# A change to a kernel

A Trainium2 kernel in Tile for eight cores. Each change is traced through the code before it is run; then its result is given, and at the end why.

## The inputs

From the reference program:

~~~python
D_MODEL = 1024
BATCH = 1
SEQ = 256
DEPTH = 2
PLE_DIM = 256
D_FF = 2752
M_HEADS = 4
M_HEAD_DIM = 256
M_WIDTH = M_HEADS * M_HEAD_DIM
M_CHUNK = 64
CONV_K = 4
A_Q_HEADS = 16
A_KV_HEADS = 4
A_HEAD_DIM = 64
A_GROUP = A_Q_HEADS // A_KV_HEADS
A_WIDTH = A_Q_HEADS * A_HEAD_DIM
A_KV_WIDTH = A_KV_HEADS * A_HEAD_DIM
WINDOW = 128
A_BLOCK = 128
EPS = 1e-6
N_IN = 4 * M_WIDTH + 2 * M_HEADS + A_WIDTH + 2 * A_KV_WIDTH + 2 * D_MODEL
kernel_name = "hybrid_mlstm_swa_macaron_ple"
_drawn_inputs = setup_float32
def setup_float32(seed: int = 0) -> dict:
    key = jax.random.key(0)
    ks = jax.random.split(key, 32)
    def w(k, fan_in, fan_out, scale=1.0):
        return jax.random.normal(k, (DEPTH, fan_in, fan_out), jnp.float32) * (scale * fan_in ** -0.5)
    def gain(k, n):
        return 1.0 + 0.05 * jax.random.normal(k, (DEPTH, n), jnp.float32)
    f_bias = jnp.linspace(3.0, 6.0, M_HEADS, dtype=jnp.float32)[None, :] + 0.1 * jax.random.normal(ks[10], (DEPTH, M_HEADS), jnp.float32)
    return {
        "x": jax.random.normal(ks[0], (BATCH, SEQ, D_MODEL), jnp.float32),
        "p": jax.random.normal(ks[1], (DEPTH, BATCH, SEQ, PLE_DIM), jnp.float32),
        "ffn1_norm": gain(ks[2], D_MODEL),
        "ffn1_w_gate": w(ks[3], D_MODEL, D_FF),
        "ffn1_w_up": w(ks[4], D_MODEL, D_FF),
        "ffn1_w_down": w(ks[5], D_FF, D_MODEL, 0.5),
        "mix_norm": gain(ks[6], D_MODEL),
        "w_in": w(ks[7], D_MODEL, N_IN),
        "m_conv_w": jax.random.normal(ks[8], (DEPTH, CONV_K, 2 * M_WIDTH), jnp.float32) * (CONV_K ** -0.5),
        "m_conv_b": 0.02 * jax.random.normal(ks[9], (DEPTH, 2 * M_WIDTH), jnp.float32),
        "m_igate_b": 0.1 * jax.random.normal(ks[11], (DEPTH, M_HEADS), jnp.float32),
        "m_fgate_b": f_bias,
        "m_out_norm": gain(ks[12], M_WIDTH),
        "a_q_norm": gain(ks[13], A_HEAD_DIM),
        "a_k_norm": gain(ks[14], A_HEAD_DIM),
        "a_sinks": 0.5 * jax.random.normal(ks[15], (DEPTH, A_Q_HEADS), jnp.float32),
        "w_branch_m": w(ks[16], M_WIDTH, D_MODEL),
        "w_branch_a": w(ks[17], A_WIDTH, D_MODEL),
        "w_out": w(ks[18], D_MODEL, D_MODEL, 0.5),
        "ffn2_norm": gain(ks[19], D_MODEL),
        "ffn2_w_gate": w(ks[20], D_MODEL, D_FF),
        "ffn2_w_up": w(ks[21], D_MODEL, D_FF),
        "ffn2_w_down": w(ks[22], D_FF, D_MODEL, 0.5),
        "ple_norm": gain(ks[23], D_MODEL),
        "ple_gate_w": w(ks[24], D_MODEL, D_MODEL),
        "ple_proj_w": w(ks[25], PLE_DIM, D_MODEL, 0.5),
    }
def setup_float32(seed=0):
    import zlib
    import numpy as np
    out = dict(_drawn_inputs(seed))
    spreads = {}
    factors = {'ffn1_norm': 3.786,
     'mix_norm': 3.174,
     'm_conv_b': 46.192,
     'm_igate_b': 200.0,
     'm_out_norm': 5.676,
     'a_q_norm': 8.0,
     'a_k_norm': 8.0,
     'a_sinks': 56.852,
     'ffn2_norm': 4.157,
     'ple_norm': 37.663}
    for name, (base, spread) in spreads.items():
        noise = np.random.default_rng([zlib.crc32(name.encode()), seed]).standard_normal(out[name].shape)
        drawn = base * np.exp(spread * noise) if base else spread * noise
        out[name] = __import__('jax').numpy.asarray(drawn.astype(out[name].dtype))
    for name, factor in factors.items():
        out[name] = (out[name] * factor).astype(out[name].dtype)
    return out
def setup_inputs():
    return {k: jnp.asarray(v).astype(jnp.bfloat16) for k, v in setup_float32(0).items()}
~~~

## The kernel

This version passes the check below.

~~~python
import math
import concourse.bass as bass
from concourse import mybir
BF = mybir.dt.bfloat16
HF = mybir.dt.float16
F32 = mybir.dt.float32
AF = mybir.ActivationFunctionType
ALU = mybir.AluOpType
AX = mybir.AxisListType
GROUP = [list(range(8))]
ALL = ("core_a", "core_b", "hbm")
PAIR = ("core_a", "core_b")
P = 128
T = 256
KC = 8
EPS = 1e-6
HALF = (slice(0, 128), slice(128, 256))
def input_shard_spec():
    return {
        "ffn1_w_gate": (None, None, ALL),
        "ffn1_w_up": (None, None, ALL),
        "ffn1_w_down": (None, ALL, None),
        "mix_norm": (None, ALL),
        "m_igate_b": (None, PAIR),
        "m_fgate_b": (None, PAIR),
        "m_out_norm": (None, ALL),
        "a_sinks": (None, ALL),
        "w_branch_m": (None, None, ALL),
        "w_branch_a": (None, None, ALL),
        "w_out": (None, None, ALL),
        "ffn2_norm": (None, ALL),
        "ffn2_w_gate": (None, None, ALL),
        "ffn2_w_up": (None, None, ALL),
        "ffn2_w_down": (None, ALL, None),
        "ple_norm": (None, ALL),
        "ple_gate_w": (None, None, ALL),
        "ple_proj_w": (None, None, ALL),
    }
def kernel(tc, ins, outs):
    nc = tc.nc
    pid = nc.sync.partition_id()
    head = nc.sync.snap(pid // 2)
    with (
        tc.sbuf_pool(name="const", bufs=1) as cp,
        tc.sbuf_pool(name="wts", bufs=1) as wp,
        tc.sbuf_pool(name="exch", bufs=1) as xp,
        tc.sbuf_pool(name="work", bufs=2) as kp,
        tc.psum_pool(name="ps", bufs=1) as pp,
    ):
        Kernel(tc, nc, ins, outs, pid, head, cp, wp, xp, kp, pp).run()
class Kernel:
    def __init__(self, tc, nc, ins, outs, pid, head, cp, wp, xp, kp, pp):
        self.tc, self.nc, self.ins, self.outs = tc, nc, ins, outs
        self.pid, self.head = pid, head
        self.cp, self.wp, self.xp, self.kp, self.pp = cp, wp, xp, kp, pp
    def const(self, name, shape, dt):
        return self.cp.tile(shape, dt, name=name, tag=name)
    def work(self, name, shape, dt, bufs=2):
        if name in ("it", "ft", "ab", "lf", "nm"):
            return self.kp.tile(shape, dt, name=name, tag="rowf", bufs=3)
        if name in ("am", "d2", "hm", "ma", "mm", "tp", "pls", "gz"):
            return self.kp.tile(shape, dt, name=name, tag="f32", bufs=4)
        if name in ("hb", "ho"):
            return self.kp.tile(shape, dt, name=name, tag={"hb": "hg", "ho": "sq"}[name], bufs=2)
        if name in ("aqk", "ar", "tg", "asq", "qn", "act", "hmb", "ha", "mg", "e2"):
            bufs = 1
        return self.kp.tile(shape, dt, name=name, tag=name, bufs=bufs)
    def psA(self, name, dt=F32, shape=None):
        return self.pp.tile(shape or [P, 512], dt, name=name, tag="A", bufs=4)
    def psB(self, name, dt=F32, shape=None):
        return self.pp.tile(shape or [P, 512], dt, name=name, tag="B", bufs=3)
    def psS(self, name, dt=F32, shape=None):
        return self.pp.tile(shape or [P, 512], dt, name=name, tag="S", bufs=1)
    def run(self):
        nc, tc = self.nc, self.tc
        self.h = self.const("hres", [P, T], F32)
        self.last = None
        mine = nc.tensor.partition_id()
        self.mate = nc.tensor.snap(nc.s_assert_within(mine // 2 * 4 + 1 - mine, 0, 7, skip_runtime_bounds_check_because="the index with its lowest bit flipped stays below 8"))
        self.load_x()
        self.plan()
        self.need("f1", 0)
        self.need("f1d", 0)
        self.early_params()
        for n in ("qk", "aqk", "if"):
            self.need("mix" + n, 0)
        self.late_params()
        self.consts()
        self.pend = []
        self.sem_i = self.hi = self.ai = 0
        self.shared = {}
        with tc.collective(replica_groups=GROUP, shared_outs=self.exchange_tiles(), sems=60) as cc:
            self.cc = cc
            eng = mybir.EngineType
            guard = tc.manual_schedule(engines={eng.PE, eng.Activation, eng.DVE, eng.Pool})
            guard.__enter__()
            self.pool_params()
            self.first_input()
            self.masks()
            for L in range(2):
                self.ffn(L, "f1", 2 + L)
                self.mix(L, 4 + L)
                self.ffn(L, "f2", 6 + L)
                self.ple(L, 1 if L == 0 else None)
            guard.__exit__(None, None, None)
    def table(self, name):
        self.nc.scalar.preload_act_table_set({"silu": "silu_and_others", "ln": "natural_log_exp_and_others"}[name])
    def mm(self, *a, **k):
        self.last = self.nc.tensor.matmul(*a, **k)
        return self.last
    def warm(self, n):
        if n <= 0:
            return
        pw = self.psS("wm")
        for _ in range(n):
            self.nc.tensor.matmul(pw[:], self.wz[:, 0:P], self.wz[:], start=True, stop=True)
    def emit(self, gate):
        key, cost, fn = self.queue.pop(0)
        d = fn()
        if gate is not None:
            self.tc.add_manual_dep(d.ins, gate.ins.name, mybir.DependencyInfo(mybir.DependencyClass.Sync, mybir.DependencyReason.DATA), reason="weight load pacing")
        return cost
    def pump(self, us, gate=None):
        self.credit = min(self.credit + us, 6.0)
        while self.queue and self.credit > 0.5 * self.queue[0][1]:
            self.credit -= self.emit(gate or self.last)
    def need(self, nm, L):
        while any(q[0] == (nm, L) for q in self.queue):
            self.emit(self.last)
        return self.W[{"mix": "mix", "pps": "ple", "f1d": "f1", "f2d": "f2"}.get(nm[:3], nm), L]
    def plan(self):
        nc, ins = self.nc, self.ins
        pid, head = self.pid, self.head
        self.W, self.queue, self.credit = {}, [], 0.0
        W = self.W
        def lazy(key, name, shape, bufs=2):
            def get():
                d = W.setdefault(key, {})
                if name not in d:
                    d[name] = self.wtile(name, shape, bufs)
                return d[name]
            return get
        def add(key, cost, out, src):
            self.queue.append((key, cost, lambda: nc.sync.dma_start(out=out(), in_=src())))
        def ffn(L, nm, key):
            key = (key, L)
            wg, wu, wd = lazy(key, "wg", [P, KC, 344]), lazy(key, "wu", [P, KC, 344]), lazy(key, "wd", [P, 3, 1024])
            for t, n in ((wg, "_w_gate"), (wu, "_w_up")):
                for k in (0, 4):
                    add(key, 1.0, lambda t=t, k=k: t()[:, k : k + 4, :], lambda n=n, k=k: ins[nm + n][L].rearrange("(k p) f -> p k f", p=P)[:, k : k + 4, :])
            d = ins[nm + "_w_down"]
            kd = (key[0] + "d", L)
            for m in range(2):
                add(kd, 0.75, lambda m=m: wd()[:, m, :], lambda m=m: d[L, m * P : (m + 1) * P, :])
            add(kd, 0.5, lambda: wd()[0:88, 2, :], lambda: d[L, 256:344, :])
        def mix(L):
            key = ("mix", L)
            win = ins["w_in"]
            def sub(n):
                return ("mix" + n, L)
            def sl(s, t, c0, off, n, cost, ks=(0, 8)):
                add(sub(s), cost, lambda: t()[:, ks[0] : ks[1], c0 : c0 + n], lambda: win[L, :, bass.ds(off, n)].rearrange("(k p) f -> p k f", p=P)[:, ks[0] : ks[1], :])
            qk = lazy(key, "wqk", [P, KC, 256])
            for o in range(2):
                sl("qk", qk, o * P, pid * P + o * 1024, P, 1.4)
            aqk = lazy(key, "waqk", [P, KC, 256])
            sl("aqk", aqk, 0, pid * P + 4104, P, 1.4)
            t = lazy(key, "wifr", [P, KC, 8])
            add(sub("if"), 0.45, lambda: t()[:], lambda: win[L, :, 4096:4104].rearrange("(k p) f -> p k f", p=P))
            g = lazy(key, "wgt", [P, KC, 384])
            sl("aqj", aqk, 128, head * 64 + 5128, 64, 0.8)
            for k in (0, 4):
                sl("o", g, 0, pid * P + 3072, P, 0.7, (k, k + 4))
            v = lazy(key, "wv", [P, KC, 320])
            sl("v", v, 0, pid * P + 2048, P, 1.4)
            sl("v", v, 128, head * 512 + 2176 - pid * P, P, 1.4)
            sl("v", v, 256, head * 64 + 5384, 64, 0.8)
            b = lazy(key, "wb", [P, 3, KC, P])
            half = ((0, 4), (4, 8))
            def br(o, n):
                for k, e in half:
                    add(sub("b"), 0.73, lambda k=k, e=e: b()[:, o, k:e], lambda k=k, e=e: ins[n][L].rearrange("(k p) f -> p k f", p=P)[:, k:e, :])
            for ks in half:
                sl("g", g, 256, pid * P + 6664, P, 0.73, ks)
            for ks in half:
                sl("g", g, 128, pid * P + 5640, P, 0.73, ks)
            br(0, "w_branch_m")
            br(1, "w_branch_a")
            br(2, "w_out")
        def ple(L):
            key = ("ple", L)
            wg, wp, pn = lazy(key, "wpg", [P, KC, P]), lazy(key, "wpp", [P, 2, P]), lazy(key, "pn", [P, 2, T])
            kp = ("pps", L)
            add(kp, 0.4, lambda: pn()[:], lambda: ins["p"][L, 0].rearrange("(a p) f -> p a f", p=P))
            add(kp, 0.4, lambda: wp()[:], lambda: ins["ple_proj_w"][L].rearrange("(k p) f -> p k f", p=P))
            return lambda: add(key, 1.4, lambda: wg()[:], lambda: ins["ple_gate_w"][L].rearrange("(k p) f -> p k f", p=P))
        for L in range(2):
            ffn(L, "ffn1", "f1")
            mix(L)
            rest = ple(L)
            ffn(L, "ffn2", "f2")
            rest()
    def share(self, L, name, shape, dt, init=None, bufs=1):
        key = (L, name)
        if key not in self.shared:
            t = self.work(name, shape, dt, bufs=bufs)
            if init is not None:
                init(t)
            self.shared[key] = t
        return self.shared[key]
    def consts(self):
        nc = self.nc
        self.identf = self.const("identf", [P, P], F32)
        self.wz = self.const("wz", [P, 512], BF)
        nc.vector.memset(self.wz[:], 0.0)
        self.ident = self.const("ident", [P, P], BF)
        nc.gpsimd.memset(self.ident[:], 1.0)
        nc.gpsimd.affine_select(self.ident[:], self.ident[:], pattern=[[-1, P]], compare_op=ALU.is_equal, fill=0.0, base=0, channel_multiplier=1)
        nc.vector.tensor_copy(self.identf[:], self.ident[:])
        self.identh = self.const("identh", [P, P], HF)
        nc.vector.tensor_copy(self.identh[:], self.ident[:])
        self.ones = self.const("ones", [P, P], BF)
        nc.vector.memset(self.ones[:], 1.0)
        self.inv_d = self.const("inv_d", [8, 1], BF)
        nc.vector.memset(self.inv_d[:], 1.0 / 1024)
        self.blk = self.const("blk", [P, P], BF)
        nc.vector.memset(self.blk[:], 0.0)
        nc.vector.memset(self.blk[0:64, 0:64], 1.0 / 64)
        nc.vector.memset(self.blk[64:128, 64:128], 1.0 / 64)
        self.nhalf = self.const("nhalf", [P, 2], F32)
        nc.vector.memset(self.nhalf[:], -0.5)
        self.epsc = self.const("epsc", [P, 1], F32)
        nc.vector.memset(self.epsc[:], EPS)
        self.inv8 = self.const("inv8", [8, P], BF)
        nc.vector.memset(self.inv8[:], 1.0 / 1024)
        self.eps8 = self.const("eps8", [8, P], BF)
        nc.vector.memset(self.eps8[:], EPS / 1024)
        self.eps2 = self.const("eps2", [P, 1], F32)
        nc.vector.memset(self.eps2[:], EPS * EPS)
        self.lneps = self.const("lneps", [1, 1], F32)
        nc.vector.memset(self.lneps[:], math.log(EPS))
        self.onerow = self.const("onerow", [1, T], F32)
        nc.vector.memset(self.onerow[:], 1.0)
        self.rcm = self.const("rcm", [33, T], F32)
        nc.vector.memset(self.rcm[:], 0.0)
        nc.vector.memset(self.rcm[32:33, :], -1.0)
        self.rgo = self.const("rgo", [33, T], F32)
        nc.vector.memset(self.rgo[:], 0.0)
        nc.vector.memset(self.rgo[0:1, :], 1.0)
        self.onerowb = self.const("onerowb", [1, P], BF)
        nc.vector.memset(self.onerowb[:], 1.0)
    def masks(self):
        nc = self.nc
        self.maskT = self.const("maskT", [P, P], BF)
        nc.gpsimd.memset(self.maskT[:], 0.0)
        nc.gpsimd.affine_select(self.maskT[:], self.maskT[:], pattern=[[1, P]], compare_op=ALU.is_ge, fill=-1e30, base=0, channel_multiplier=-1)
        self.maskA = self.const("maskA", [P, 2, P], BF)
        nc.gpsimd.memset(self.maskA[:], 0.0)
        nc.gpsimd.affine_select(self.maskA[:, 0, :], self.maskA[:, 0, :], pattern=[[1, P]], compare_op=ALU.is_gt, fill=-1e30, base=0, channel_multiplier=-1)
        nc.gpsimd.affine_select(self.maskA[:, 1, :], self.maskA[:, 1, :], pattern=[[-1, P]], compare_op=ALU.is_ge, fill=-1e30, base=0, channel_multiplier=1)
    def exchange_tiles(self):
        xp = self.xp
        n = 3
        self.hT = [xp.tile([P, KC, T], HF, name=f"hT{i}", tag=f"hT{i}") for i in range(n)]
        self.st = [xp.tile([8, T], BF, name=f"st{i}", tag=f"st{i}") for i in range(n)]
        self.a2a = [xp.tile([P, KC, T], HF, name=f"a2a{i}", tag=f"a2a{i}") for i in range(2)]
        self.hmG = xp.tile([P, KC, T], HF, name="hmG", tag="hmG")
        self.haG = xp.tile([P, KC, T], HF, name="haG", tag="haG")
        self.mgG = xp.tile([P, KC, T], HF, name="mgG", tag="mgG")
        self.qkG = xp.tile([P, 8, 2, T], HF, name="qkG", tag="qkG")
        self.outG = xp.tile([P, 2, KC, P], BF, name="outG", tag="outG")
        return [t[:] for t in [*self.hT, *self.st, *self.a2a, self.hmG, self.haG, self.mgG, self.qkG, self.outG]]
    def sem(self):
        s = self.cc.sems[self.sem_i]
        self.sem_i += 1
        return s
    def gather(self, dst, src, pat="R p f -> S p R f", **kw):
        s = self.sem()
        kw = kw or {"repeat": pat}
        inc = self.cc.remote_dma_broadcast_einops(dst, src, remote_sem=s, **kw)
        self.cc.wait_inc(s, inc, acquire=[dst])
    def load_x(self):
        nc = self.nc
        x = self.ins["x"]
        self.xa = self.kp.tile([P, 2, 1024], BF, name="xa", tag="dn", bufs=1)
        for a in range(2):
            nc.sync.dma_start(out=self.xa[:, a, :], in_=x[0, a * P : (a + 1) * P, :])
        self.xo = self.const("xo", [P, 2, P], BF)
        self.prow = self.const("prow", [10, P], BF)
        self.frow = self.const("frow", [8, P], BF)
        ins = self.ins
        nc.scalar.dma_start(out=self.frow[:], in_=ins["ffn1_norm"][0].rearrange("(k p) -> k p", p=P))
        self.crow = self.const("crow", [10, 2 * P], BF)
    def pool_params(self):
        nc, ins = self.nc, self.ins
        for i, n in enumerate(("mix_norm", "ffn2_norm", "ple_norm", "m_out_norm")):
            nc.gpsimd.dma_start(out=self.prow[2 + 2 * i : 4 + 2 * i, :], in_=ins[n][:, :])
        self.arow = self.const("arow", [4, P], BF)
        for i, n in enumerate(("a_q_norm", "a_k_norm")):
            nc.gpsimd.dma_start(out=self.arow[2 * i : 2 * i + 2, 0:64], in_=ins[n][:, :])
        self.sinkb = self.const("sink_b", [P, 4], BF)
        nc.gpsimd.dma_start(out=self.sinkb[:], in_=ins["a_sinks"][:, :].flatten()[None, :].to_broadcast([P, 4]))
        self.gbb = self.const("gb_b", [1, 4], BF)
        nc.gpsimd.dma_start(out=self.gbb[:, 0:2], in_=ins["m_igate_b"][:, :].rearrange("l o -> o l"))
        nc.gpsimd.dma_start(out=self.gbb[:, 2:4], in_=ins["m_fgate_b"][:, :].rearrange("l o -> o l"))
    def early_params(self):
        nc, ins = self.nc, self.ins
        nc.sync.dma_start(out=self.prow[0:2, :], in_=ins["ffn1_norm"][:, bass.ds(self.pid * P, P)])
        nc.sync.dma_start(out=self.xo[:], in_=ins["x"][0, :, bass.ds(self.pid * P, P)].rearrange("(a p) f -> p a f", p=P))
    def late_params(self):
        nc, ins = self.nc, self.ins
        for o in range(2):
            nc.sync.dma_start(out=self.crow[0:8, o * P : (o + 1) * P], in_=ins["m_conv_w"][:, :, bass.ds(self.pid * P + o * 1024, P)].rearrange("l j c -> (l j) c"))
            nc.sync.dma_start(out=self.crow[8:10, o * P : (o + 1) * P], in_=ins["m_conv_b"][:, bass.ds(self.pid * P + o * 1024, P)])
    def first_input(self):
        nc = self.nc
        xT = self.xT = self.hT[2]
        self.warm(7)
        self.gf = self.const("gf", [P, 8], F32)
        pw = self.psS("pgf", BF, [P, 8])
        nc.tensor.transpose(pw[:], self.frow[:], self.ident[0:8, 0:8])
        nc.vector.tensor_copy(self.gf[:], pw[:])
        self.xms = self.const("xms", [P, 2], F32)
        self.table("silu")
        junk = self.kp.tile([P, 1024], BF, name="junk", tag="sc", bufs=2)
        for a in range(2):
            nc.scalar.activation(junk[:], self.xa[:, a, :], AF.Square, scale=1.0 / 32, accum_out=self.xms[:, a : a + 1])
        for half in range(2):
            pt = self.psA("xtp", BF, [P, 4, T])
            for a in range(2):
                for k in range(4):
                    kk = half * 4 + k
                    nc.tensor.transpose(pt[:, k, a * P : (a + 1) * P], self.xa[:, a, kk * P : (kk + 1) * P], self.ident[:])
            for k in range(4):
                kk = half * 4 + k
                if kk in (4, 6):
                    nc.scalar.activation(xT[:, kk, :], pt[:, k, :], AF.Copy, scale=self.gf[:, kk : kk + 1])
                else:
                    nc.vector.tensor_scalar(xT[:, kk, :], pt[:, k, :], self.gf[:, kk : kk + 1], None, ALU.mult)
    def params_a(self):
        nc = self.nc
        pw = self.psB("pgp", BF, [P, 16])
        nc.tensor.transpose(pw[:, 0:10], self.prow[:], self.ident[0:10, 0:10])
        pt = self.psB("pt", BF, [P, T])
        for a in range(2):
            nc.tensor.transpose(pt[:, a * P : (a + 1) * P], self.xo[:, a, :], self.ident[:])
        self.gp = self.const("gp", [P, 10], F32)
        nc.vector.tensor_copy(self.gp[:], pw[:, 0:10])
        nc.vector.tensor_copy(self.h[:], pt[:])
        self.gph = self.const("gph", [P, 8], F32)
        nc.vector.tensor_scalar(self.gph[:], self.gp[:, 0:8], 0.5, None, ALU.mult)
        self.g_mo = self.const("g_mo", [P, 2], F32)
        nc.vector.tensor_scalar(self.g_mo[:], self.gp[:, 8:10], 0.5, None, ALU.mult)
    def params_b(self):
        nc = self.nc
        pc = self.psA("pcw", BF, [P, 2, 16])
        for i in range(2):
            nc.tensor.transpose(pc[:, i, 0:10], self.crow[:, i * P : (i + 1) * P], self.ident[0:10, 0:10])
        self.cwp = self.const("cwp", [P, 2, 10], F32)
        nc.vector.tensor_copy(self.cwp[:], pc[:, :, 0:10])
    def params_c(self):
        nc = self.nc
        pw = self.psS("pga", BF, [P, 16])
        nc.tensor.transpose(pw[:, 10:14], self.arow[:], self.ident[0:4, 0:4])
        self.ga = self.const("ga", [P, 4], F32)
        nc.vector.tensor_copy(self.ga[:], pw[:, 10:14])
    def pool_consts(self):
        nc = self.nc
        nc.gpsimd.tensor_copy(self.arow[:, 64:128], self.arow[:, 0:64])
        self.sink = self.const("sink", [P, 4], F32)
        nc.gpsimd.tensor_copy(self.sink[:], self.sinkb[:])
        self.nsink = self.const("nsink", [P, 4], F32)
        nc.gpsimd.tensor_scalar(self.nsink[:], self.sink[:], -1.0, None, ALU.mult)
        self.gb = self.const("gb", [1, 4], F32)
        nc.gpsimd.tensor_copy(self.gb[:], self.gbb[:])
    def conv_diag(self, L):
        nc = self.nc
        dg = self.wp.tile([P, 2, 4, P], BF, name="dg", tag="dg", bufs=1)
        for i in range(2):
            for j in range(4):
                nc.vector.tensor_scalar(dg[:, i, j, :], self.ident[:], self.cwp[:, i, 4 * L + j : 4 * L + j + 1], None, ALU.mult)
        return dg
    def wtile(self, name, shape, bufs):
        return self.wp.tile(shape, BF, name=name, tag=name, bufs=bufs)
    def pre_h(self, gi):
        if gi is None:
            return None
        hgp = self.work("hgp", [P, T], F32, bufs=1)
        self.nc.vector.tensor_scalar(hgp[:], self.h[:], self.gp[:, gi : gi + 1], None, ALU.mult)
        return hgp
    def send_h(self, x, src, hgp, gi):
        nc = self.nc
        ts = HALF[x]
        i = self.hi % 3
        hg = self.work("hg", [P, P], HF)
        self.hg = nc.vector.scalar_tensor_tensor(hg[:], src, self.gph[:, gi : gi + 1], hgp[:, ts], ALU.mult, ALU.add)
        self.gather(self.hT[i][:, :, ts], hg[:])
        nc.vector.scalar_tensor_tensor(self.h[:, ts], src, 0.5, self.h[:, ts], ALU.mult, ALU.add)
        sq = self.work("sq", [P, P], BF)
        nc.scalar.activation(sq[:], self.h[:, ts], AF.Square)
        self.hi += x
        return sq, i
    def send_st(self, x, sq):
        nc = self.nc
        ts = HALF[x]
        sq, i = sq
        ps = self.psS("pst", F32, [1, P])
        nc.tensor.matmul(ps[:], self.ones[:, 0:1], sq[:], start=True, stop=True)
        row = self.work("row", [1, P], BF)
        nc.scalar.activation(row[:], ps[:], AF.Copy)
        self.gather(self.st[i][:, ts], row[:], pat="R p f -> S (R p) f")
    def defer(self, x, sq):
        self.pend.append((x, sq))
    def flush(self):
        for x, sq in self.pend:
            self.send_st(x, sq)
        self.pend = []
    def recv(self):
        i = (self.hi - 1) % 3
        return self.hT[i], self.st[i]
    def rstd_col(self, x, st, k=1.0):
        nc = self.nc
        rcol = self.work("rcol", [P, 1], F32, bufs=4)
        vc = self.work("vc", [P, 1], F32)
        if st is None:
            nc.vector.tensor_scalar(vc[:], self.xms[:, x : x + 1], EPS, None, ALU.add)
        else:
            ps = self.psA("pcol", F32, [P, 1])
            self.mm(ps[:], st[:, HALF[x]], self.inv_d[:], start=True, stop=True)
            nc.vector.tensor_scalar(vc[:], ps[:], k, k * EPS, ALU.mult, ALU.add)
        nc.gpsimd.tensor_tensor(rcol[:], vc[:], self.nhalf[:, 0:1], ALU.pow)
        return rcol
    def ffn(self, L, nm, gnext):
        nc = self.nc
        w = self.need(nm, L)
        wg, wu = w["wg"], w["wu"]
        if (nm, L) == ("f1", 0):
            hT, st = self.xT, None
        else:
            hT, st = self.recv()
        a2a = self.a2a[self.ai % 2]
        self.ai += 1
        act = self.work("act", [P, 3, T], HF)
        def proj(wt, x, tag, pump):
            ps = (self.psB if wt is wg else self.psA)(tag, F32, [P, 344])
            for k in range(KC):
                self.mm(ps[:], hT[:, k, HALF[x]], wt[:, k, :], start=(k == 0), stop=(k == 7))
                if k == 3:
                    if x == 0:
                        self.flush()
                    if (nm, L) != ("f1", 0):
                        self.pump(pump)
            return ps
        def glu(pg, pu, rcol):
            sg = self.work("sg", [P, 344], HF)
            nc.scalar.activation(sg[:], pg[:], AF.Silu, scale=rcol[:])
            at = self.work("t1", [P, 344], HF)
            nc.vector.scalar_tensor_tensor(at[:], pu[:], rcol[:], sg[:], ALU.mult, ALU.mult)
            return at
        def turn(x, at):
            ts = HALF[x]
            pt = self.psB("ptr", HF, [P, 3, P])
            for m in range(3):
                mw = 128 if m < 2 else 88
                nc.tensor.transpose(pt[0:mw, m, :], at[:, m * P : m * P + mw], self.identh[:])
            nc.vector.tensor_copy(act[:, 0:2, ts], pt[:, 0:2, :])
            nc.scalar.activation(act[0:88, 2, ts], pt[0:88, 2, :], AF.Copy)
        if nm == "f2":
            self.pump(2.1)
        pg0 = proj(wg, 0, "pgg", 2.1 if nm == "f1" else 0.0)
        r0 = self.rstd_col(0, st)
        pu0 = proj(wu, 0, "pgu", 2.0)
        a0 = glu(pg0, pu0, r0)
        pg1 = proj(wg, 1, "pgg", 2.0)
        r1 = self.rstd_col(1, st)
        turn(0, a0)
        pu1 = proj(wu, 1, "pgu", 1.6)
        a1 = glu(pg1, pu1, r1)
        dn = self.work("dn", [P, 2, KC, P], HF, 1)
        wd = self.need(nm + "d", L)["wd"]
        if (nm, L) == ("f1", 0):
            self.pool_consts()
        for x in range(2):
            ts = HALF[x]
            pd = [self.psA(f"pd{i}", F32, [P, 4, P]) for i in range(2)]
            for m in range(3):
                mw = 128 if m < 2 else 88
                for c in range(KC):
                    self.mm(pd[c // 4][:, c % 4, :], wd[0:mw, m, c * P : (c + 1) * P], act[0:mw, m, ts], start=(m == 0 and c % 4 == 0), stop=(m == 2), skip_group_check=True)
                if x == 0 and m == 1:
                    turn(1, a1)
            nc.vector.tensor_copy(dn[:, x, 0:4, :], pd[0][:])
            ev = nc.scalar.activation(dn[:, x, 4:8, :], pd[1][:], AF.Copy)
            self.gather(a2a[:, :, ts], dn[:, x], rearrange="R p S f -> S p R f")
            if (nm, L) == ("f1", 0):
                self.credit = 0.0
                self.pump(0.7, ev)
                if x == 1:
                    self.params_a()
        hgp = self.pre_h(gnext)
        self.warm(2)
        self.hop("po", lambda x, k: (self.ident[:], a2a[:, k, HALF[x]]), hgp, gnext, pump=0.7 if (nm, L) == ("f1", 0) else 0.0)
    def hop(self, name, operands, hgp, gnext, late=False, pump=0.0):
        sq, sq0 = None, None
        for x in range(2):
            po = self.psB(name, F32, [P, P])
            for k in range(KC):
                lhs, rhs = operands(x, k)
                self.mm(po[:], lhs, rhs, start=(k == 0), stop=(k == 7))
            sq = self.send_h(x, po[:], hgp, gnext)
            if x == 0:
                sq0 = sq
                if pump:
                    self.pump(pump, self.hg)
            if x == late:
                self.warm(3 if x == 0 else 0)
                self.send_st(0, sq0)
        self.defer(1, sq)
    def prep_mix(self, L):
        nc = self.nc
        self.need("mixif", L)
        self.need("mixaqk", L)
        w = self.need("mixaqj", L)
        head = nc.gpsimd.snap(nc.gpsimd.partition_id() // 2)
        nc.gpsimd.memset(w["waqk"][:, :, 192:256], 0.0)
        for i in range(2):
            nc.gpsimd.tensor_copy(w["waqk"][:, :, 192 + 32 * i : 193 + 32 * i], w["wifr"][:, :, bass.ds(head + 4 * i, 1)])
    def mix(self, L, gnext):
        nc = self.nc
        hT, st = self.recv()
        w = self.need("mixaqk", L)
        Ls = slice(L, L + 1)
        W = lambda n, s, d, b=2: self.work(n, s, d, bufs=b)
        z = W("z", [P, 2, T + 3], HF, 1)
        nc.vector.memset(z[:, :, 0:3], 0.0)
        qk = W("qkT", [P, 2, T], HF, 1)
        v = W("vv", [P, 2, 320], HF, 1)
        kn = W("kn", [64, T], HF, 1)
        rB = W("rB", [1, T], F32, 1)
        rcm, rgo = self.rcm, self.rgo
        if L == 0:
            self.params_b()
        dg = self.conv_diag(L)
        hgp = self.pre_h(gnext)
        gz = W("gz3", [P, 3, T], HF, 1)
        tg = W("tg", [P, 3, T], HF)
        def proj(ps, wt, c0):
            for k in range(KC):
                self.mm(ps, wt[:, k, c0 : c0 + P], hT[:, k, :], start=(k == 0), stop=(k == 7))
        def gmm(i):
            pg = self.psA("pg3", F32, [P, T])
            proj(pg[:], w["wgt"], i * P)
            return pg
        def gev(i, pg):
            nc.vector.tensor_tensor(gz[:, i, :], pg[:], R[:], ALU.mult)
            nc.scalar.activation(tg[:, i, :], gz[:, i, :], AF.Tanh, scale=0.5)
        self.need("mixqk", L)
        self.need("mixo", L)
        pzs = [self.psB("pz", F32, [P, T]) for i in range(2)]
        pg0 = self.psB("pg3", F32, [P, T])
        paq = [None, None]
        rcol = W("rcol2", [P, 2], F32)
        vc = W("vc2", [P, 2], F32)
        asq = W("asq", [P, 2, T], BF)
        R = W("R", [P, T], F32, 1)
        def part(ps, wt, c0, x, ks=range(KC)):
            for k in ks:
                self.mm(ps[:, HALF[x]], wt[:, k, c0 : c0 + P], hT[:, k, HALF[x]], start=(k == 0), stop=(k == 7))
        def stat(x):
            pcol = self.psA("pcol", F32, [P, 1])
            self.mm(pcol[:], st[:, HALF[x]], self.inv_d[:], start=True, stop=True)
            nc.vector.tensor_scalar(vc[:, x : x + 1], pcol[:], EPS, None, ALU.add)
            nc.gpsimd.tensor_tensor(rcol[:, x : x + 1], vc[:, x : x + 1], self.nhalf[:, 0:1], ALU.pow)
        def spread(x):
            self.mm(pr[:, HALF[x]], rcol[:, x : x + 1].to_broadcast([P, P]), self.identf[:], start=True, stop=True)
        part(pzs[0], w["wqk"], 0, 0)
        stat(0)
        part(pzs[1], w["wqk"], P, 0, range(0, 4))
        self.flush()
        part(pzs[1], w["wqk"], P, 0, range(4, 8))
        pr = self.psS("pr", F32, [P, T])
        spread(0)
        part(pg0, w["wgt"], 0, 0)
        self.credit = 0.0
        self.pump(3.0)
        self.prep_mix(L)
        part(pzs[0], w["wqk"], 0, 1)
        stat(1)
        part(pzs[1], w["wqk"], P, 1)
        paq = [self.psA("paq", F32, [P, T]) for i in range(2)]
        for k in range(KC):
            self.mm(paq[1][:], w["waqk"][:, k, P : 2 * P], hT[:, k, :], start=(k == 0), stop=(k == 7))
            if k == 3:
                spread(1)
        part(pg0, w["wgt"], 0, 1)
        nc.scalar.activation(R[:], pr[:], AF.Copy)
        nc.scalar.activation(asq[:, 1, :], paq[1][:], AF.Square)
        for i in range(2):
            nc.vector.tensor_tensor(z[:, i, 3 : 3 + T], pzs[i][:], R[:], ALU.mult)
        ift = W("ift", [33, T], F32, 1)
        nc.vector.tensor_tensor(ift[:], paq[1][64:97, :], R[64:97], ALU.mult)
        nc.vector.tensor_tensor(gz[:, 0, :], pg0[:], R[:], ALU.mult)
        if L == 0:
            self.params_c()
        self.need("mixv", L)
        ft = W("ft", [1, T], F32)
        nc.vector.tensor_scalar(ft[:], ift[32:33, :], self.gb[:, 2 + L : 3 + L], None, ALU.add)
        ab = W("ab", [1, T], F32)
        nc.vector.scalar_tensor_tensor(ab[:], ft[:], -1.0, ft[:], ALU.mult, ALU.max)
        nc.vector.tensor_scalar(ft[:], ft[:], 0.0, None, ALU.min)
        nc.vector.tensor_scalar(ift[0:1, :], ift[0:1, :], self.gb[:, Ls], None, ALU.add)
        for i in range(2):
            pcv = self.psB("pcv", F32, [P, T])
            for j in range(4):
                self.mm(pcv[:], dg[:, i, j, :], z[:, i, j : j + T], start=(j == 0), stop=(j == 3))
            nc.scalar.activation(qk[:, i, :], pcv[:], AF.Silu, bias=self.cb(L, i))
        nc.scalar.activation(tg[:, 0, :], gz[:, 0, :], AF.Tanh, scale=0.5)
        proj(paq[0][:], w["waqk"], 0)
        nc.vector.tensor_copy(asq[:, 0, :], paq[0][:])
        nc.vector.tensor_tensor(asq[:, 0, :], asq[:, 0, :], paq[0][:], ALU.mult)
        nc.vector.tensor_scalar(tg[:, 0, :], tg[:, 0, :], 1.0, None, ALU.add)
        self.pump(3.5)
        self.table("ln")
        self.gather(self.qkG[:].rearrange("p r i t -> p r (i t)"), qk[:].rearrange("p i t -> p (i t)"))
        nc.scalar.activation(ab[:], ab[:], AF.Exp, scale=-1.0)
        nc.scalar.activation(ab[:], ab[:], AF.Ln, bias=1.0)
        def vproj(a):
            pv = self.psB("pv", F32, [P, 320])
            for k in range(KC):
                self.mm(pv[:], hT[:, k, HALF[a]], w["wv"][:, k, :], start=(k == 0), stop=(k == 7))
            return pv
        pvs = [vproj(0)]
        pss = self.psB("pss", F32, [P, 2, T])
        for i in range(2):
            self.mm(pss[:, i, :], self.eps8[:], st[:], start=(i == 0), stop=False, skip_group_check=True)
        for i in range(2):
            self.mm(pss[:, i, :], self.blk[:], asq[:, i, :], start=False, stop=True, skip_group_check=True)
        self.pump(1.5)
        ar = W("ar", [P, 2, T], F32)
        nc.scalar.activation(ar[:], pss[:], AF.Ln, bias=self.eps2[:])
        nc.scalar.activation(ar[:], ar[:], AF.Exp, scale=-0.5)
        pvs.append(vproj(1))
        for a in range(2):
            nc.scalar.activation(v[:, a, :], pvs[a][:], AF.Copy, scale=rcol[:, a : a + 1])
        self.pump(2.0)
        nc.vector.tensor_tensor_scan(rB[:], ft[:], ab[:], 0.0, ALU.add, ALU.subtract)
        nc.vector.tensor_tensor(rcm[0:1, :], ift[0:1, :], rB[:], ALU.subtract)
        nc.vector.tensor_tensor_scan(rgo[32:33, :], self.onerow[:], rcm[0:1, :], 0.0, ALU.mult, ALU.max)
        qn = W("qn", [64, 2, T], HF)
        nc.vector.scalar_tensor_tensor(kn[:], paq[1][0:64, :], self.ga[0:64, 2 + L : 3 + L], ar[0:64, 1, :], ALU.mult, ALU.mult)
        for e in range(2):
            es = slice(e * 64, (e + 1) * 64)
            nc.vector.scalar_tensor_tensor(qn[:, e, :], paq[0][es, :], self.ga[es, L : L + 1], ar[es, 0, :], ALU.mult, ALU.mult)
        nm = W("nm", [1, T], F32)
        nc.gpsimd.tensor_copy(nm[:], rgo[32:33, :])
        nc.gpsimd.tensor_tensor(nm[:], nm[:], rB[:], ALU.add)
        nc.gpsimd.tensor_scalar(nm[:], nm[:], -28.0, None, ALU.max)
        pG = self.psA("pG", F32, [P, 3, P])
        for i in (0, 2):
            self.mm(pG[:, i, :], self.ident[:], self.maskT[:], start=(i == 0), stop=False, skip_group_check=True)
        pscs = []
        def psc_mask(a):
            psc = self.psA("psc", F32, [P, 2, (a + 1) * P])
            pscs.append(psc)
            mk = self.maskA[:, 1 - a : 2, :]
            for e in range(2):
                self.mm(psc[:, e, :], self.ident[:], mk, start=(e == 0), stop=False, skip_group_check=True)
        def psc_mm(a):
            for e in range(2):
                self.mm(pscs[a][:, e, :], qn[:, e, HALF[a]], kn[:, 0 : (a + 1) * P], start=False, stop=True, skip_group_check=True)
        psc_mask(0)
        pSs, Pms = [], []
        for x in range(2):
            pS = self.psB("pS", F32, [P, 2, P])
            for j in range(x + 1):
                self.mm(pS[:, j, :], qk[:, 1, HALF[j]], qk[:, 0, HALF[x]], start=(j == 0), stop=False, skip_group_check=True)
            pSs.append(pS)
        mate = bass.ds(self.mate, 1)
        for x in range(2):
            for j in range(x + 1):
                self.mm(pSs[x][:, j, :], self.qkG[:, mate, 1, HALF[j]].squeeze(1), self.qkG[:, mate, 0, HALF[x]].squeeze(1), start=False, stop=True, skip_group_check=True)
        for i, (a, b) in enumerate(((0, 0), (0, 1), (1, 1))):
            self.mm(pG[:, i, :], rcm[:, HALF[a]], rgo[:, HALF[b]], start=False, stop=True, skip_group_check=True)
        psc_mm(0)
        psc_mask(1)
        psc_mm(1)
        self.warm(1)
        am = W("am3", [P, 3, P], F32, 1)
        nc.scalar.activation(am[:], pG[:], AF.Exp)
        e2 = W("e2", [1, T], BF)
        nc.scalar.activation(e2[:], nm[:], AF.Exp, scale=-2.0, bias=self.lneps[:])
        self.pump(2.3)
        for x in range(2):
            Pm = W("Pm", [P, 2, P], HF)
            nc.vector.scalar_tensor_tensor(Pm[:, 0 : x + 1, :], pSs[x][:, 0 : x + 1, :], 0.0625, am[:, x : 2 * x + 1, :], ALU.mult, ALU.mult)
            Pms.append(Pm)
        scs = {}
        def soft(a):
            nk = a + 1
            psc = pscs[a]
            mx = W("mx", [P, 2], F32)
            nc.vector.tensor_reduce(mx[:], psc[:], AX.X, ALU.max)
            cols = slice(2 * L, 2 * L + 2)
            nmx = W("nmx", [P, 2], F32)
            nc.vector.scalar_tensor_tensor(nmx[:], mx[:], -0.125, self.nsink[:, cols], ALU.mult, ALU.min)
            es_ = W("es_", [P, 2], F32)
            nc.vector.tensor_tensor(es_[:], self.sink[:, cols], nmx[:], ALU.add)
            pe = W("pe", [P, 2, nk * P], F32)
            rs = W("rs", [P, 2], F32)
            scs[a] = (nk, pe, rs, es_)
            softs[a] = (psc, nmx)
        softs = {}
        def soft_act(a):
            nk, pe, rs, es_ = scs[a]
            psc, nmx = softs[a]
            for e in range(2):
                nc.scalar.activation(pe[:, e, :], psc[:, e, :], AF.Exp, bias=nmx[:, e : e + 1], scale=0.125, accum_out=rs[:, e : e + 1])
            nc.scalar.activation(es_[:], es_[:], AF.Exp)
        pTs = {}
        def probs(a):
            nk, pe, rs, es_ = scs[a]
            if a == 0:
                self.rs_fin(rs, es_)
            pb = W("pb", [P, 2, nk * P], HF)
            for e in range(2):
                nc.vector.tensor_scalar(pb[:, e, :], pe[:, e, :], rs[:, e : e + 1], None, ALU.mult)
            pTs[a] = (nk, pb)
        def probs_tr(a):
            nk, pb = pTs[a]
            ptp = self.psB("ptp", HF, [P, 2, 2, P])
            for e in range(2):
                for n in range(nk):
                    nc.tensor.transpose(ptp[:, e, n, :], pb[:, e, n * P : (n + 1) * P], self.identh[:])
            pTs[a] = (nk, ptp)
        def probs_out(a):
            nk, ptp = pTs[a]
            pT = W("pT", [P, 2, 2, P], HF)
            nc.vector.tensor_copy(pT[:, :, 0:nk, :], ptp[:, :, 0:nk, :])
            pTs[a] = (nk, pT)
        hms, sqns, d2s, pns = [], [], [], []
        soft(0)
        soft_act(0)
        soft(1)
        for x in range(2):
            Pm = Pms[x]
            pn = self.psA("pn", F32, [P, 3, P])
            for i in range(3):
                for j in range(x + 1):
                    lhs = v[:, j, i * P : (i + 1) * P] if i < 2 else self.ones[:]
                    self.mm(pn[:, i, :], lhs, Pm[:, j, :], start=(j == 0), stop=(j == x))
            sqn = W("sqn", [P, 2, P], BF)
            nc.scalar.activation(sqn[:], pn[:, 0:2, :], AF.Square, scale=1.0 / 16)
            d2 = W("d2", [P, P], F32)
            nc.scalar.activation(d2[:], pn[:, 2, :], AF.Square, scale=1e-3)
            self.warm(1)
            pns.append(pn)
            sqns.append(sqn)
            d2s.append(d2)
        soft_act(1)
        probs(0)
        self.warm(1)
        hmb = W("hmb", [P, 2, P], HF)
        for x in range(2):
            pq = self.psB("pq", F32, [P, 2, P])
            self.mm(pq[:, 1, :], self.onerowb[:], e2[:, HALF[x]], start=True, stop=True, skip_group_check=True)
            for i in range(2):
                self.mm(pq[:, 0, :], self.ones[:], sqns[x][:, i, :], start=False, stop=(i == 1), skip_group_check=True)
            d2 = d2s[x]
            nc.vector.tensor_tensor(d2[:], d2[:], pq[:, 1, :], ALU.max)
            nc.vector.scalar_tensor_tensor(d2[:], d2[:], 1e-19, pq[:, 0, :], ALU.max, ALU.add)
            nc.scalar.activation(d2[:], d2[:], AF.Ln)
            nc.scalar.activation(d2[:], d2[:], AF.Exp, scale=-0.5)
        for x in range(2):
            hm1 = W("hm1", [P, P], F32)
            nc.vector.scalar_tensor_tensor(hm1[:], pns[x][:, 0, :], self.g_mo[:, Ls], tg[:, 0, HALF[x]], ALU.mult, ALU.mult)
            hms.append(hm1)
        self.table("silu")
        self.rs_fin(*scs[1][2:])
        self.hm_out(0, hmb, hms[0], d2s[0])
        probs(1)
        self.hm_out(1, hmb, hms[1], d2s[1])
        probs_tr(0)
        self.need("mixg", L)
        pg2 = gmm(2)
        pg1 = gmm(1)
        probs_tr(1)
        probs_out(0)
        probs_out(1)
        ha = W("ha", [P, 2, P], HF)
        for a in range(2):
            nk, pT = pTs[a]
            pha = self.psB("pha", F32, [P, P])
            for e in range(2):
                for n in range(nk):
                    self.mm(pha[e * 64 : (e + 1) * 64, :], v[:, n, 256:320], pT[:, e, n, :], start=(n == 0), stop=(n == nk - 1))
            nc.vector.tensor_copy(ha[:, a, :], pha[:])
            self.gather(self.haG[:, :, HALF[a]], ha[:, a, :])
        gev(1, pg1)
        gev(2, pg2)
        self.pump(1.05)
        self.need("mixb", L)
        mms = []
        for x in range(2):
            ts = HALF[x]
            pm = self.psB("pm", F32, [P, P])
            for k in range(KC):
                self.mm(pm[:], w["wb"][:, 0, k, :], self.hmG[:, k, ts], start=(k == 0), stop=(k == 7))
            mm = W("mm", [P, P], F32)
            nc.vector.scalar_tensor_tensor(mm[:], tg[:, 1, ts], 1.0, pm[:], ALU.add, ALU.mult)
            mms.append(mm)
        plT = self.ple_tr(L)
        mg = W("mg", [P, 2, P], HF)
        for x in range(2):
            ts = HALF[x]
            pa = self.psB("pa", F32, [P, P])
            for k in range(KC):
                self.mm(pa[:], w["wb"][:, 1, k, :], self.haG[:, k, ts], start=(k == 0), stop=(k == 7))
            ma = W("ma", [P, P], F32)
            nc.vector.scalar_tensor_tensor(ma[:], tg[:, 2, ts], 1.0, pa[:], ALU.add, ALU.mult)
            nc.vector.tensor_tensor(mg[:, x, :], mms[x][:], ma[:], ALU.add)
            self.gather(self.mgG[:, :, ts], mg[:, x, :])
        self.ple_proj(L, plT)
        self.warm(2)
        self.hop("po2", lambda x, k: (w["wb"][:, 2, k, :], self.mgG[:, k, HALF[x]]), hgp, gnext, True)
    def rs_fin(self, rs, es_):
        self.nc.vector.tensor_tensor(rs[:], rs[:], es_[:], ALU.add)
        self.nc.vector.reciprocal(rs[:], rs[:])
    def hm_out(self, x, hmb, hm1, d2):
        self.nc.vector.tensor_tensor(hmb[:, x, :], hm1[:], d2[:], ALU.mult)
        self.gather(self.hmG[:, :, HALF[x]], hmb[:, x, :])
    def cb(self, L, i):
        return self.cwp[:, i, 8 + L : 9 + L]
    def ple_tr(self, L):
        nc = self.nc
        w = self.need("pps", L)
        wp, pn = w["wpp"], w["pn"]
        pT = self.kp.tile([P, 2, T], BF, name="plT", tag="asq", bufs=1)
        ptp = self.psB("pltp", BF, [P, 2, T])
        for f in range(2):
            for a in range(2):
                nc.tensor.transpose(ptp[:, f, a * P : (a + 1) * P], pn[:, a, f * P : (f + 1) * P], self.ident[:])
        nc.vector.tensor_copy(pT[:], ptp[:])
        return pT
    def ple_proj(self, L, pT):
        nc = self.nc
        wp = self.W["ple", L]["wpp"]
        pl = self.psB("pl", F32, [P, 2, P])
        for x in range(2):
            for f in range(2):
                self.mm(pl[:, x, :], pT[:, f, HALF[x]], wp[:, f, :], start=(f == 0), stop=(f == 1))
        pls = self.pls = self.kp.tile([P, 2, P], HF, name="plsb", tag="plsb", bufs=1)
        nc.vector.tensor_copy(pls[:], pl[:])
    def ple(self, L, gnext):
        nc = self.nc
        w = self.need("ple", L)
        wg, pls = w["wpg"], self.pls
        hT, st = self.recv()
        def proj(x):
            pg = self.psB("plg", F32, [P, P])
            for k in range(KC):
                self.mm(pg[:], hT[:, k, HALF[x]], wg[:, k, :], start=(k == 0), stop=(k == 7))
            return pg
        def gate(x, pg, rcol):
            tp = self.work("tp", [P, P], F32)
            nc.scalar.activation(tp[:], pg[:], AF.Tanh, scale=rcol[:])
            t2 = self.work("t2", [P, P], HF if gnext is not None else F32)
            nc.vector.scalar_tensor_tensor(t2[:], tp[:], 1.0, pls[:, x, :], ALU.add, ALU.mult)
            return t2
        pg0 = proj(0)
        r0 = self.rstd_col(0, st, 4.0)
        self.flush()
        hgp = self.pre_h(gnext)
        t0 = gate(0, pg0, r0)
        self.warm(2)
        pg1 = proj(1)
        if gnext is None:
            pht = self.psA("pht", F32, [P, 2, P])
            for x in range(2):
                nc.tensor.transpose(pht[:, x, :], self.h[:, HALF[x]], self.identf[:])
        def turn(t2):
            pt = self.psB("ptl", HF, [P, P])
            nc.tensor.transpose(pt[:], t2[:], self.identh[:])
            return pt
        if gnext is None:
            r1 = self.rstd_col(1, st, 4.0)
            self.finish(0, t0, pht)
            self.finish(1, gate(1, pg1, r1), pht)
            return
        p0 = turn(t0)
        r1 = self.rstd_col(1, st, 4.0)
        s0 = self.send_h(0, p0[:], hgp, gnext)
        self.pump(0.8, self.hg)
        self.warm(5)
        t1 = gate(1, pg1, r1)
        p1 = turn(t1)
        s1 = self.send_h(1, p1[:], hgp, gnext)
        self.send_st(0, s0)
        self.defer(1, s1)
    def finish(self, x, t2, pht):
        nc = self.nc
        ho = self.work("ho", [P, P], BF)
        nc.vector.scalar_tensor_tensor(ho[:], t2[:], 0.5, pht[:, x, :], ALU.mult, ALU.add)
        self.gather(self.outG[:, x, :, :], ho[:])
        nc.sync.dma_start(out=self.outs[0][0, HALF[x], :], in_=self.outG[:, x, :, :].rearrange("p r f -> p (r f)"))
~~~

## The check

Each version is built for the chip and then run in the instruction-level simulator with its race detector on. The run must end, and the outputs must be finite and agree with the reference within bounds. A version can fail by a data race, a semaphore race, a deadlock, NaN or inf, wrong values, a read of memory that it has not written, or a refusal by the build. The simulator fills memory that was never written with NaN and refuses most reads of bytes that still belong to an earlier tile. Tile gives a tile its slot at its first write; tiles of one tag take their slots in the order in which the code first writes them, while other ready work may be reordered; a deadlock over slots is found when the kernel is built.

## Change 1, to the kernel above

~~~diff
--- before.py
+++ after.py
@@ -75,8 +75,6 @@
         nc, tc = self.nc, self.tc
         self.h = self.const("hres", [P, T], F32)
         self.last = None
-        mine = nc.tensor.partition_id()
-        self.mate = nc.tensor.snap(nc.s_assert_within(mine // 2 * 4 + 1 - mine, 0, 7, skip_runtime_bounds_check_because="the index with its lowest bit flipped stays below 8"))
         self.load_x()
         self.plan()
         self.need("f1", 0)
@@ -94,6 +92,8 @@
             eng = mybir.EngineType
             guard = tc.manual_schedule(engines={eng.PE, eng.Activation, eng.DVE, eng.Pool})
             guard.__enter__()
+            mine = nc.tensor.partition_id()
+            self.mate = nc.tensor.snap(nc.s_assert_within(mine // 2 * 4 + 1 - mine, 0, 7, skip_runtime_bounds_check_because="the index with its lowest bit flipped stays below 8"))
             self.pool_params()
             self.first_input()
             self.masks()
@@ -499,7 +499,7 @@
                     self.params_a()
         hgp = self.pre_h(gnext)
         self.warm(2)
-        self.hop("po", lambda x, k: (self.ident[:], a2a[:, k, HALF[x]]), hgp, gnext, pump=0.7 if (nm, L) == ("f1", 0) else 0.0)
+        self.hop("po", lambda x, k: (self.ident[:], a2a[:, k, HALF[x]]), hgp, gnext)
     def hop(self, name, operands, hgp, gnext, late=False, pump=0.0):
         sq, sq0 = None, None
         for x in range(2):
@@ -540,8 +540,6 @@
         rcm, rgo = self.rcm, self.rgo
         if L == 0:
             self.params_b()
-        dg = self.conv_diag(L)
-        hgp = self.pre_h(gnext)
         gz = W("gz3", [P, 3, T], HF, 1)
         tg = W("tg", [P, 3, T], HF)
         def proj(ps, wt, c0):
@@ -555,7 +553,6 @@
             nc.vector.tensor_tensor(gz[:, i, :], pg[:], R[:], ALU.mult)
             nc.scalar.activation(tg[:, i, :], gz[:, i, :], AF.Tanh, scale=0.5)
         self.need("mixqk", L)
-        self.need("mixo", L)
         pzs = [self.psB("pz", F32, [P, T]) for i in range(2)]
         pg0 = self.psB("pg3", F32, [P, T])
         paq = [None, None]
@@ -575,24 +572,32 @@
             self.mm(pr[:, HALF[x]], rcol[:, x : x + 1].to_broadcast([P, P]), self.identf[:], start=True, stop=True)
         part(pzs[0], w["wqk"], 0, 0)
         stat(0)
+        dg = self.conv_diag(L)
         part(pzs[1], w["wqk"], P, 0, range(0, 4))
         self.flush()
         part(pzs[1], w["wqk"], P, 0, range(4, 8))
+        self.warm(2 - L)
         pr = self.psS("pr", F32, [P, T])
         spread(0)
-        part(pg0, w["wgt"], 0, 0)
         self.credit = 0.0
-        self.pump(3.0)
+        if L:
+            part(pg0, w["wgt"], 0, 0)
+            self.pump(3.0)
+        else:
+            self.pump(3.5)
         self.prep_mix(L)
         part(pzs[0], w["wqk"], 0, 1)
         stat(1)
+        hgp = self.pre_h(gnext)
         part(pzs[1], w["wqk"], P, 1)
         paq = [self.psA("paq", F32, [P, T]) for i in range(2)]
         for k in range(KC):
             self.mm(paq[1][:], w["waqk"][:, k, P : 2 * P], hT[:, k, :], start=(k == 0), stop=(k == 7))
             if k == 3:
                 spread(1)
-        part(pg0, w["wgt"], 0, 1)
+        self.need("mixo", L)
+        for x in range(L, 2):
+            part(pg0, w["wgt"], 0, x)
         nc.scalar.activation(R[:], pr[:], AF.Copy)
         nc.scalar.activation(asq[:, 1, :], paq[1][:], AF.Square)
         for i in range(2):
~~~

### Trace

1. Hunks in order.
   - `run`: the `mine`/`self.mate` register code on PE moves from before `load_x` to inside the collective and the manual schedule.
   - `ffn`: the `hop` call loses `pump=0.7` for f1 of layer 0 (weight DMA queue, credit).
   - `mix` head: `conv_diag`, `pre_h` and `need("mixo")` go.
   - `mix` middle: `conv_diag` returns after `stat(0)` (tag dg, DVE). `warm(2 - L)` is new (tag S). The first half of `pg0` runs early only for L=1; L=0 pumps 3.5. `pre_h` returns after `stat(1)`. `need("mixo")` and `for x in range(L, 2)` precede the remaining `pg0` work (tag B).

2. Does `self.mate` exist before its reader? The reader is `mate = bass.ds(self.mate, 1)` in `mix`, traced after the new lines. The snap is still on `nc.tensor`, the engine whose matmuls use it. For core 0 the value is 0+1-0 = 1, for core 1 it is 0+1-1 = 0, for core 7 it is 12+1-7 = 6. `prep_mix` likewise takes a partition id and a snap on Pool inside the same guard. No branch lies between definition and use.

3. Is the L=0 weight queue still complete without the hop pump? `run` has emitted f1, f1d, qk, aqk and if, so the front is aqj (0.8). In f1, x=0 sets the credit to 0 and pumps 0.7; 0.7 > 0.4 emits aqj. At x=1, 0.7 > 0.35 emits the first o half, leaving 0, which is not above 0.35. The second o half used to go out in the hop; it is now at the front when `mix(0)` starts.
   With credit 0, `pump(3.5)` emits o (2.8 left), v (1.4) and v (0), and stops at the 0.8 v. The second o half is therefore issued before `part(pg0, ...)`, and `need("mixo", L)` guarantees it anyway. L=0 does not touch `wgt` before that line, because its early part is under `if L:`.

4. For L=1, `part(pg0, w["wgt"], 0, 0)` comes before `need("mixo", 1)`. Could the lazy tile be missing, giving a KeyError, or have only k 0..3 loaded? Only the pumps decide this, so they are run by hand.
   - `mix(0)`: `need("mixv")` emits the last v. `pump(3.5)`: four g and one b, credit -0.15. `pump(1.5)`: two b, -0.11. `pump(2.0)`: three b, -0.30. `pump(2.3)`: two pps and one f2 load, 0.2. `pump(1.05)`: one f2 load, 0.25.
   - `ffn(0,"f2")`: `need` emits the other two f2 loads. 2.1 gives 2.35: three f2d loads, 0.35. 0.0: none. 2.0: ple gate and one f1 load of layer 1, -0.05. 2.0: two f1 loads, -0.05. 1.6: the fourth f1 load and one f1d, -0.2.
   - `ple(0)`: 0.8 gives 0.6: second f1d, -0.15.
   - `ffn(1,"f1")`: 2.1 gives 1.95: last f1d and one qk, 0.05. 2.0: second qk, 0.65; aqk needs more than 0.7. 2.0 gives 2.65: aqk, if and aqj, about 0. 1.6: both o halves, 0.2.
   Both halves of `wgt` for layer 1 are thus in program order before `mix(1)`. Its early matmuls read written bytes, ordered behind those DMAs by Tile's tracking.

5. Does `pg0` get each column once? L=0: `range(0, 2)` gives x=0 and x=1. L=1: x=0 early, then `range(1, 2)` gives x=1. Each part has start at k=0 and stop at k=7, and neither half is reopened. The second start clears the bank's bits but not its data, as the Trainium skill's PSUM page says, and the first half is complete by then. `gz[:, 0, :]` reads `pg0` afterwards.

6. Can the later first write of `pg0` upset the tag B slots? The B order is pz, pz, pg3, then pcv. Between the old and the new place of its first write the other PSUM tiles first written are A tiles (pcol, paq). Three B slots cover the three, and pcv waits on a pz whose reader is the z multiply on DVE, earlier in program order than the convolution. No cycle.

7. Tag S has one slot. The sequence is now `pst` (from `flush`, read by the ACT copy to `row`), `wm`, then `pr`. `wm` waits for the ACT copy; `pr` waits for `wm`'s one or two matmuls. `pr` is first written at `spread(0)`, after `warm` has finished being traced, and is read by the `R` copy. The warm matmuls read only `wz`, memset in `consts`, and nobody reads `wm`. `params_c` takes S only after `pr`'s last reader.

8. Is `dg` written before the convolution? `conv_diag` reads `ident` and `cwp`; `params_b` still precedes it for L=0. The reader is the `pcv` matmul, far later. For L=1 the single slot is reused after layer 0's convolution. On DVE it sits after `vc` of half 0 and before `vc` of half 1. Half 0's statistics were sent in the preceding hop; half 1's go out through `flush`, whose compute needs PE and ACT only. `spread(0)` depends on the earlier `vc` and a Pool op. DVE therefore blocks nobody in a circle.

9. Does `pre_h` after `stat(1)` still see the right `h`? The ffn hop's two updates of `self.h` are traced before `mix`, and the next update is in `po2`'s hop, which is also the first reader of this `hgp`. Its single slot was last read in the ffn hop. The wait for half 1 concerns statistics already sent by `flush`.

10. Could the new pump placement lock the SP queue? At L=0 its gate is `self.last`, the `spread(0)` matmul (`warm` does not set `last`). Nothing PE must do before `spread(0)` needs a load queued behind it: qk and aqk were issued in `run`. The 0.8 v load is gated on the last `pg0` matmul, whose own o load lies ahead of it on SP. Layer 1 pumps 3.0 as before. Semaphore use in `gather` does not change in count or order.

11. Weighing: the riskiest new access is layer 1's early `wgt` read ahead of its `need`; `pu1 = proj(wu, 1, "pgu", 1.6)` closes it, since that pump has issued both o halves. The remaining moves keep writer before reader and the slot orders. The forecast is that the version passes.

Verdict before the run: it passes the check (chance of passing: 92 in 100).

### Result

The version passed the check.

## Why change 1 passed

A near version deadlocked:

~~~text
concourse.bass_interp.DeadlockException: Deadlock detected!
Tile wm_526 (needed by I-527, InstMatmult from kernel.py::116) is waiting for a slot of tag 'S' of pool 'ps' (bufs=1); all of that tag's slots are held by pr_520.
If the tiles on a line above must be live at the same time, raise bufs= for their tag or give some of them another tag.
Core 0, ins I-528, InstMatmult from kernel.py::116 deadlocked waiting for instruction I-527, InstMatmult from kernel.py::116 to start in instruction I-528
Core 0, ins I-534, InstMatmult from kernel.py::109 deadlocked waiting for instruction I-528, InstMatmult from kernel.py::116 to start in instruction I-534
[cut]
~~~

From that version to this one:

~~~diff
--- before.py
+++ after.py
@@ -577,4 +577,5 @@
         self.flush()
         part(pzs[1], w["wqk"], P, 0, range(4, 8))
+        self.warm(2 - L)
         pr = self.psS("pr", F32, [P, T])
         spread(0)
@@ -585,5 +586,4 @@
         else:
             self.pump(3.5)
-            self.warm(2)
         self.prep_mix(L)
         part(pzs[0], w["wqk"], 0, 1)
~~~

The rule, from the stated check and the near version's message, is that a tile takes its slot at its first write and that a tag's tiles are first written in code order. `psS` gives tag S `bufs=1`.

At L=0 the near version ran `self.warm(2)` after `self.pump(3.5)`, so `wm_526` came after `spread(0)` had given the slot to `pr_520`. `pr` is released only after its last reader, `nc.scalar.activation(R[:], pr[:], AF.Copy)`. That copy also needs `spread(1)`, which the code writes on PE after the warm matmuls. The message fits: I-527 in `warm` waits for the slot held by `pr_520`, I-528 waits for I-527, and I-534, issued through `mm`, waits for I-528. I-534 is likely a matmul of the following `part(pzs[0], w["wqk"], 0, 1)`.

Here `self.warm(2 - L)` stands before `pr = self.psS("pr", F32, [P, T])`. Its slot comes from `pst` in `flush`, freed by the ACT copy into `row`. `wm` has no reader, so `pr` waits only for two matmuls at L=0 and one at L=1. At L=0 the next S tile, `pga` in `params_c`, comes after the `R` copy; at L=1 the next is the `wm` of the later `self.warm(1)`, also after it.

On a chip. No chip run of this version is shown, and a pass in the simulator leaves that open.

The trace in hindsight. The forecast was right. Step 7 decided it: it lists `pst`, `wm`, `pr` in the single S slot and puts the start of `pr` after `warm`, which is the order that the near version broke. The credits of steps 3 and 4 and the core numbers of step 2 recount correctly. Step 8's "needs PE and ACT only" covers the printed compute of `flush`; the engine that issues the `gather` is not printed, so that part stays open. The pass settles, for the check, the doubts about slots in step 6, circular waits in step 8 and load pacing in step 10.

To carry over. When a filler write that borrows a single-slot PSUM tag is moved, check that no tile of that tag is between its first write and its last reader there, above all when that reader needs later work on the same engine.
